# A change to a kernel

A Trainium2 kernel in raw Bass for eight cores. Each change is traced through the code before it is run; then its result is given, and at the end why.

## The inputs

From the reference program:

~~~python
D_MODEL = 1024
BATCH = 16
SEQ = 2048
DEPTH = 2
HEAD_DIM_A = 64
N_HEADS_A = 6
D_A = N_HEADS_A * HEAD_DIM_A
HEAD_DIM_B = 96
N_HEADS_B = 4
D_B = N_HEADS_B * HEAD_DIM_B
POOL_WINDOWS = (2, 4, 8, 16)
N_GROUPS_C = len(POOL_WINDOWS)
GROUP_DIM_C = 64
D_C = N_GROUPS_C * GROUP_DIM_C
D_MIX = D_A + D_B + D_C
D_IN = 2 * D_A + 2 * D_B + D_C
CONV_WIDTH = 31
CHUNK = 128
D_FF = ((8 * D_MODEL // 3 + 255) // 256) * 256
RMS_EPS = 1e-6
LN_EPS = 1e-5
kernel_name = "hybrid_conv_gmlp_pool_block"
def setup_inputs(seed: int = 0) -> dict:
    key = jax.random.key(seed)
    ks = jax.random.split(key, 20)
    n = lambda k, shape, s: jax.random.normal(k, shape, jnp.float32) * s
    L = DEPTH
    return {
        "x": n(ks[0], (BATCH, SEQ, D_MODEL), 1.0),
        "norm1_g": 1.0 + n(ks[1], (L, D_MODEL), 0.02),
        "w_in": n(ks[2], (L, D_MODEL, D_IN), D_MODEL ** -0.5),
        "conv_w": n(ks[3], (L, CONV_WIDTH, D_A), CONV_WIDTH ** -0.5),
        "conv_b": n(ks[4], (L, D_A), 0.01),
        "conv_ln_g": 1.0 + n(ks[5], (L, D_A), 0.02),
        "conv_ln_b": n(ks[6], (L, D_A), 0.01),
        "w_pw": n(ks[7], (L, D_A, D_A), D_A ** -0.5),
        "sg_ln_g": 1.0 + n(ks[8], (L, D_B), 0.02),
        "sg_ln_b": n(ks[9], (L, D_B), 0.01),
        "w_s": n(ks[10], (L, N_HEADS_B, CHUNK, CHUNK), CHUNK ** -0.5),
        "b_s": 1.0 + n(ks[11], (L, N_HEADS_B, CHUNK), 0.02),
        "w_pool": n(ks[12], (L, N_GROUPS_C, GROUP_DIM_C, GROUP_DIM_C), GROUP_DIM_C ** -0.5),
        "pool_scale": 1.0 + n(ks[13], (L, D_C), 0.02),
        "w_out": n(ks[14], (L, D_MIX, D_MODEL), D_MIX ** -0.5),
        "norm2_g": 1.0 + n(ks[15], (L, D_MODEL), 0.02),
        "w_gate_up": n(ks[16], (L, D_MODEL, 2 * D_FF), D_MODEL ** -0.5),
        "w_down": n(ks[17], (L, D_FF, D_MODEL), D_FF ** -0.5),
        "final_g": 1.0 + n(ks[18], (D_MODEL,), 0.02),
    }
~~~

## The kernel

This version passes the check below. Parts that the changes do not touch are left out, as marked.

~~~python
from collections import deque
import numpy as np
import concourse.bass as bass
import concourse.mybir as mybir
from concourse.bass_utils import run_bass_kernel_spmd
F32 = mybir.dt.float32
BF16 = mybir.dt.bfloat16
AF = mybir.ActivationFunctionType
ALU = mybir.AluOpType
D = 1024
S = 2048
NT = 512
NJ = S // NT
DA = 384
DB = 384
DC = 256
# ... lines 17 to 21 left out
NBLK = S // TB
NI = 8
NG = DA // NI
# ... lines 25 to 55 left out
class Prog:
# ... lines 57 to 61 left out
    def buf(self, *key, rng=None, grp=None):
# ... lines 63 to 74 left out
        elif rng is not None:
            assert b.rng == rng, (key, b.rng, rng)
        return b
    def add(self, engname, fn, reads=(), writes=(), dma=False, final=False):
        e = self.eng[engname]
        deps = {}
        def need(tok):
            if tok is None:
                return
            k, v = tok
            if deps.get(k, 0) < v:
                deps[k] = v
        for b in reads:
            need(b.w)
            for o in b.ov:
                need(o.w)
        for b in writes:
            need(b.w)
            for t in b.r.items():
                need(t)
            for o in b.ov:
                need(o.w)
                for t in o.r.items():
                    need(t)
        if dma:
# ... lines 100 to 104 left out
            if prev:
                need((k, prev))
# ... lines 107 to 122 left out
        e.ops.append((fn, waits, tok, dma))
        ws = set(id(b) for b in writes)
        for b in writes:
            b.w = tok
            b.r = {}
        for b in reads:
# ... lines 129 to 134 left out
    def emit(self, nc):
        keys = set()
        for e in self.eng.values():
            for fn, waits, tok, dma in e.ops:
                keys.add(tok[0])
                for k, v in waits:
                    keys.add(k)
# ... lines 142 to 145 left out
        with nc.Block() as block:
            def mk(e):
                def body(eh):
                    for fn, waits, tok, dma in e.ops:
# ... lines 150 to 152 left out
                        ins.then_inc(sems[tok[0]], 16 if dma else 1)
# ... lines 154 to 167 left out
def build_program(nseq=2, depth=2):
    nc = bass.Bass("TRN2", target_bir_lowering=False)
    P = Prog()
    L = depth
    def din(name, shape):
        return nc.dram_tensor(name, list(shape), F32, kind="ExternalInput").ap()
    x_d = din("x", [nseq, S, D])
    w_a_d = din("w_a", [L, 128, 8, 2 * DA])
    w_uv_d = din("w_uv", [L, 128, 8, 2 * DB])
    w_z_d = din("w_z", [L, 128, 8, DC])
    conv_t_d = din("conv_t", [L, 128, NG * ND * TB])
    conv_b_d = din("conv_b", [L, 32, DA])
    w_pw_d = din("w_pw", [L, 128, 3, DA])
    sg_ln_g_d = din("sg_ln_g", [L, DB])
    sg_ln_b_d = din("sg_ln_b", [L, DB])
    w_s_d = din("w_s", [L, 128, 4, 128])
    w_pool_d = din("w_pool", [L, 128, 2, 128])
    w_out_d = din("w_out", [L, 128, 8, D])
    w_gu_d = din("w_gate_up", [L, NF // 2, 128, 2, 8, 256])
    w_down_d = din("w_down", [L, 128, NF, D])
    pv_d = din("pvec", [128, L, NPV])
    final_g_d = din("final_g", [D])
    out_d = nc.dram_tensor("out", [nseq, S, D], F32, kind="ExternalOutput").ap()
    wod = [nc.dram_tensor("wod%d" % i, [128, 5, D], BF16, kind="Internal").ap() for i in range(L)]
    yd = [nc.dram_tensor("yd%d" % i, [S, DA], BF16, kind="Internal").ap() for i in range(2)]
# ... lines 193 to 215 left out
    pv = alloc("pv", [128, L, NPV], F32)
# ... lines 217 to 221 left out
    r1 = alloc("r1", [128, 16], F32)
    r2 = alloc("r2", [128, 16], F32)
# ... lines 224 to 236 left out
        def b(self, *tag, lo=0, n=None, grp=None):
            n = self.nb - lo if n is None else n
            return B(self.name, *tag, rng=(self.off + lo, self.off + lo + n), grp=grp)
# ... lines 240 to 245 left out
    woB = AT("woB", 12288, [128, 2, D], BF16)
    xb = [AT("xb%d" % j, 28672 + 8192 * j, [128, 8, NT], BF16) for j in range(NJ)]
    h2T = [AT("h2T%d" % j, 28672 + 8192 * j, [128, 8, NT], BF16) for j in range(NJ)]
    ybT = [AT("ybT%d" % j, 28672 + 8192 * j, [128, 3, NT], BF16) for j in range(NJ)]
    yc = [AT("yc%d" % j, 28672 + 8192 * j + 4096, [128, 2, NT], BF16) for j in range(NJ)]
# ... lines 251 to 258 left out
    pp = AT("pp", 94208, [128, 4, DC], BF16)
    y2 = AT("y2", 98304, [128, NBLK + 2, NG], BF16)
# ... lines 261 to 265 left out
    vconv = AT("vconv", 120000, [128, NG, ND, TB], BF16)
    ug = AT("ug", 110784, [128, 4, DB], BF16)
    vg = AT("vg", 113856, [128, 4, DB], F32)
    vn2 = [AT("vn%d" % i, (120000, 126144)[i], [128, 4, DB], BF16) for i in range(2)]
    ybt = AT("ybt", 123072, [128, 4, DB], BF16)
    sgB = AT("sgB", 129216, [128, 2, DB], F32)
    sqa = [AT("sqa%d" % i, (129216, 130240, 131264, 133056)[i], [128, NT], BF16) for i in range(4)]
    cb32 = AT("cb32", 132288, [32, DA], BF16)
    wpf = AT("wpf", 96256, [128, 2, 128], F32)
# ... lines 275 to 281 stand in the diff
    osA = [AT("osA%d" % i, o, [128, D], F32) for i, o in enumerate((114688, 118784, 122880, 86016, 90112))]
    osB = [AT("osB%d" % i, o, [128, D], F32) for i, o in enumerate((77824, 81920, 86016, 90112, 104640))]
    osF = [AT("osF%d" % i, 28672 + 4096 * i, [128, D], F32) for i in range(8)]
    quads = [nc.alloc_psum_tensor("quad%d" % i, [128, 2048], F32) for i in range(2)]
    banks = [quads[i // 4][:, 512 * (i % 4):512 * (i % 4) + 512] for i in range(8)]
    bank_rr = [0]
    def next_bank():
        for _ in range(8):
            i = bank_rr[0] % 8
# ... lines 291 to 303 left out
    def dma(q, out, in_, reads=(), writes=(), final=False):
        return P.add(q, lambda e, out=out, in_=in_: e.dma_start(out=out, in_=in_), reads=reads, writes=writes,
                     dma=True, final=final)
    def mm(out, pairs, reads, writes, first=True, last=True):
# ... lines 308 to 313 left out
        return P.add("tensor", fn, reads=reads, writes=writes)
    def mms(groups, reads, writes):
# ... lines 316 to 322 left out
        return P.add("tensor", fn, reads=reads, writes=writes)
    def transposes(items, reads, writes):
# ... lines 325 to 329 left out
        return P.add("tensor", fn, reads=reads, writes=writes)
    def act_op(out, in_, func, reads, writes, scale=None, bias=None):
        def fn(e, out=out, in_=in_, func=func, scale=scale, bias=bias):
            kw = {}
            if scale is not None:
                kw["scale"] = scale
            if bias is not None:
                kw["bias"] = bias
            return e.activation(out=out, in_=in_, func=func, **kw)
        return P.add("scalar", fn, reads=reads, writes=writes)
    def vec(fn, reads, writes):
        return P.add("vector", fn, reads=reads, writes=writes)
    def pool(fn, reads, writes):
        return P.add("gpsimd", fn, reads=reads, writes=writes)
    def tt(out, in0, in1, op, reads, writes, eng="vector"):
        return P.add(eng, lambda e, out=out, in0=in0, in1=in1, op=op: e.tensor_tensor(out=out, in0=in0, in1=in1, op=op),
                     reads=reads, writes=writes)
    def ts(out, in0, s1, s2, op0, op1, reads, writes, eng="vector"):
# ... lines 348 to 351 left out
        return P.add(eng, fn, reads=reads, writes=writes)
    def stt(out, in0, scalar, in1, op0, op1, reads, writes):
        return vec(lambda e, out=out, in0=in0, scalar=scalar, in1=in1, op0=op0, op1=op1:
                   e.scalar_tensor_tensor(out=out, in0=in0, scalar=scalar, in1=in1, op0=op0, op1=op1),
                   reads=reads, writes=writes)
    bg = deque()
    lo = deque()
    nq = deque()
    hq = deque()
    done = set()
    def push(fn, tag=None, q=None):
        (bg if q is None else q).append((fn, tag))
    def pop(q):
        fn, tag = q.popleft()
        fn()
        if tag is not None:
            done.add(tag)
    pace = [0, 1, 1]
    def tick(n=1):
        for _ in range(n):
            if bg:
                pop(bg)
        pace[0] += 1
        if lo and pace[0] % pace[2] < pace[1]:
            pop(lo)
    def need(tag):
        while tag not in done:
            pop(bg)
    def need_lo(tag):
        while tag not in done:
            pop(lo)
    def pop_h():
        fn, tag, cond = hq[0]
        if cond is not None and cond not in done:
            return False
        hq.popleft()
        fn()
        if tag is not None:
            done.add(tag)
        return True
    def need_h(tag):
# ... lines 393 to 404 stand in the diff
        while lo:
            pop(lo)
    bC = B("consts")
    bPV = B("pv")
    def pvc(l, i):
        return pv[:, l, i:i + 1]
    def bxT(k, j):
        return B("xT", k, j)
    def bxb(j, k):
# ... lines 414 to 418 left out
    def x_dma(s, j, eng="sync"):
        for q in range(4):
            tb = 4 * j + q
            xs = xstage[min(s, 1)][j][q]
            dma(eng, xs[:], x_d[s, tb * 128:(tb + 1) * 128, :], [], [xs.b()])
    def load_w_a(l):
        dma("gpsimd", w_a[:, :, DA:2 * DA], w_a_d[l, :, :, DA:2 * DA], [], [w_a.b(1, grp="w_a")])
        dma("gpsimd", w_a[:, :, 0:DA], w_a_d[l, :, :, 0:DA], [], [w_a.b(0, grp="w_a")])
    def load_w_rest(s, l):
        dma("gpsimd", w_uv[:, :, DB:2 * DB], w_uv_d[l, :, :, DB:2 * DB], [], [w_uv.b(1, grp="w_uv")])
        dma("gpsimd", w_uv[:, :, 0:DB], w_uv_d[l, :, :, 0:DB], [], [w_uv.b(0, grp="w_uv")])
        dma("gpsimd", w_z[:], w_z_d[l], [], [w_z.b()])
        if s == 0:
            dma("gpsimd", w_pw[:], w_pw_d[l], [], [B("w_pw")])
        dma("gpsimd", wsT[:], w_s_d[l], [], [B("wsT")])
# ... lines 434 to 436 left out
    def load_conv(l):
        dma("gpsimd", vconv[:].rearrange("p g d t -> p (g d t)"), conv_t_d[l], [], [vconv.b()])
    def wo_b(i, h):
        if i == 3:
            return woB.b()
        return woA.b(i, h, lo=(0, 6144, 10240)[i], n=(6144, 4096, 2048)[i], grp="wo%d" % i)
    def load_wo(s, l):
        ha = [wo_b(0, 0), wo_b(0, 1)]
        hc = [wo_b(1, 0), wo_b(1, 1)]
        if s == 0:
            dma("gpsimd", woA[:, 0:3, :], w_out_d[l, :, 0:3, :], [], ha)
            dma("sync", wpf[:], w_pool_d[l], [], [wpf.b()])
            dma("gpsimd", woA[:, 3:5, :], w_out_d[l, :, 3:5, :], [], hc)
        else:
            dma("sync", woA[:, 0:3, :], wod[l][:, 0:3, :], [B("wod", l, 0)], ha)
            dma("sync", woA[:, 3:5, :], wod[l][:, 3:5, :], [B("wod", l, 1)], hc)
        dma("gpsimd", woA[:, 5, :], w_out_d[l, :, 5, :], [], [wo_b(2, 0)])
    def fuse_a(h):
        hs = slice(512 * h, 512 * h + 512)
        got = []
        for ci in range(3):
            bk, bb = next_bank()
            mm(bk[:], [(w_pw[:, mk, ci * 128:(ci + 1) * 128], woA[:, mk, hs]) for mk in range(3)],
               [B("w_pw"), wo_b(0, h)], [bb])
            got.append((bk, bb))
        for ci, (bk, bb) in enumerate(got):
            act_op(woA[:, ci, hs], bk[:], AF.Copy, [bb], [wo_b(0, h)])
    def fuse_c(l, h):
        hs = slice(512 * h, 512 * h + 512)
        if h == 0:
            for m in range(2):
                ts(wpl[:, m, :], wpf[:, m, :], pvc(l, PV_PS + m), None, ALU.mult, None, [wpf.b(), bPV], [B("wpl")])
        got = []
        for m in range(2):
            bk, bb = next_bank()
            mm(bk[:], [(wpl[:, m, :], woA[:, 3 + m, hs])], [B("wpl"), wo_b(1, h)], [bb])
            got.append((bk, bb))
        for m, (bk, bb) in enumerate(got):
            act_op(woA[:, 3 + m, hs], bk[:], AF.Copy, [bb], [wo_b(1, h)])
    def keep_wo(l):
        dma("sync", wod[l][:, 0:3, :], woA[:, 0:3, :], [wo_b(0, 0), wo_b(0, 1)], [B("wod", l, 0)])
        dma("sync", wod[l][:, 3:5, :], woA[:, 3:5, :], [wo_b(1, 0), wo_b(1, 1)], [B("wod", l, 1)])
    def ring_b(slot, h):
        return ring[slot][h].b()
    def load_ring(l, fp, slot):
        for h in range(2):
            dma("gpsimd", ring[slot][h][:], w_gu_d[l, fp, :, h], [], [ring_b(slot, h)])
    def wd_t(ci):
        return wd1 if ci == len(CHUNKS) - 1 else wd0
    def load_wd(l, ci):
        f0, nf = CHUNKS[ci]
        dma("gpsimd", wd_t(ci)[:, 0:nf, :], w_down_d[l, :, f0:f0 + nf, :], [], [bwd(ci)])
    def bwd(ci):
        return wd_t(ci).b()
    x_dma(0, 0)
    pool(lambda e: e.memset(identF[:], 1.0), [], [bC])
    pool(lambda e: e.affine_select(out=identF[:], in_=identF[:], pattern=[[-1, 128]], compare_op=ALU.is_equal,
                                   fill=0.0, base=0, channel_multiplier=1), [bC], [bC])
    pool(lambda e: e.tensor_copy(out=identb[:], in_=identF[:]), [bC], [bC])
    pool(lambda e: e.memset(onesb[:], 1.0), [], [bC])
    pool(lambda e: e.memset(mhalf[:], -0.5), [], [bC])
# ... lines 498 to 505 stand in the diff
                                   fill=0.0, base=0, channel_multiplier=1), [bC2], [bC2])
    pool(lambda e: e.affine_select(out=M8[:], in_=M8[:], pattern=[[TB, NI]], compare_op=ALU.is_ge,
# ... lines 508 to 513 stand in the diff
                              allow_small_or_imprecise_dtypes=True), [], [B("bw")])
        T = dF[:, 0, :]
        for g, w in enumerate((2, 4, 8, 16)):
            pool(lambda e, w=w: e.memset(T, 1.0 / w), [], [bC3])
            pool(lambda e: e.affine_select(out=T, in_=T, pattern=[[1, 128]], compare_op=ALU.is_ge, fill=0.0,
                                           base=0, channel_multiplier=-1), [bC3], [bC3])
            pool(lambda e, w=w: e.affine_select(out=T, in_=T, pattern=[[-1, 128]], compare_op=ALU.is_ge, fill=0.0,
                                                base=w - 1, channel_multiplier=1), [bC3], [bC3])
            tt(band[:, g, :], T, identF[:], ALU.subtract, [bC, bC3], [bC3], eng="gpsimd")
            pool(lambda e, w=w, g=g: e.memset(bandp[:, g, :], 1.0 / w), [], [bC3])
# ... lines 524 to 527 left out
    def band_vec():
        bb_ = B("bw")
        for g, w in enumerate((2, 4, 8, 16)):
            ts(bw[:, g, :], bw[:, g, :], float(w), None, ALU.min, None, [bb_], [bb_])
        vec(lambda e: e.reciprocal(out=bw, in_=bw), [bb_], [bb_])
        for g, w in enumerate((2, 4, 8, 16)):
            ts(bw[:, g, :], bw[:, g, :], 1.0 / w, None, ALU.subtract, None, [bb_], [bb_])
        pool(lambda e: e.affine_select(out=bw, in_=bw, pattern=[[0, 4], [1, 32]], compare_op=ALU.is_ge, fill=0.0,
                                       base=0, channel_multiplier=-1), [bb_], [bb_])
    def band_fin():
        bb_ = B("bw")
# ... lines 539 to 545 stand in the diff
        def sq(k):
            i = sq_rr[0] % len(sqa)
            sq_rr[0] += 1
            sqs[k] = i
            act_op(sqa[i][:], xT[:, k, jc(j)], AF.Square, [bxT(k, j)], [sqa[i].b()])
        def add(p):
            a, b = sqs[2 * p], sqs[2 * p + 1]
            tt(sqr[p % 2][:], sqa[a][:], sqa[b][:], ALU.add, [sqa[a].b(), sqa[b].b()], [B("sqr", p % 2)])
        def stat(p):
            if p == 0:
                st["bk"], st["bb"] = next_bank()
            bk, bb = st["bk"], st["bb"]
            def fn(e, bk=bk, p=p):
                ins = None
                for q in range(4):
                    ins = e.matmul(bk[:, q:q + 1], sqr[p % 2][:, q * 128:(q + 1) * 128], ocS[:, 0:1],
                                   start=(p == 0 and q == 0), stop=(p == 3), skip_group_check=True)
# ... lines 563 to 569 stand in the diff
                       scale=pvc(l, PV_G1 + k))
        def fin():
# ... lines 572 to 591 stand in the diff
            bk, bb = next_bank()
            transposes([(bk[:, q * 128:(q + 1) * 128], xs[q][:, k * 128:(k + 1) * 128], identF[:])
                        for q in range(4)], [xs[q].b() for q in range(4)] + [bC], [bb])
            if k % 2 == 0:
                act_op(xT[:, k, jc(j)], bk[:], AF.Copy, [bb], [bxT(k, j)])
            else:
                vec(lambda e, bk=bk, k=k: e.tensor_copy(out=xT[:, k, jc(j)], in_=bk[:]), [bb], [bxT(k, j)])
        for k in range(8):
            push(lambda k=k: f(k))
    def fin_store(s, j, stages):
        br = B("r", "rF", j)
        def f(q, hf):
# ... lines 604 to 612 left out
            if hf == 1:
                dma("sync", out_d[s, tb * 128:(tb + 1) * 128, :], os_[:],
                    [os_.b(0, lo=0, n=2048), os_.b(1, lo=2048, n=2048)], [], final=True)
        for q in range(4):
            for hf in range(2):
                push(lambda q=q, hf=hf: f(q, hf))
    def pre(s, j):
        if s > 0:
            fin_store(s - 1, j, osA if j < 2 else osB)
# ... lines 622 to 628 stand in the diff
        return y2.b(u, i, lo=(2 + 32 * u) * NG * 2, n=32 * NG * 2, grp="y2")
    def toep_b(b, i):
        return toep.b(b, i, lo=3072 * b, n=3072, grp="toep")
    def xc_b(b):
        return [xc.b(b, 0, lo=0, n=12288, grp="xc"), xc.b(b, 1, lo=61440, n=12288, grp="xc")]
    xcv = xc[:, :, 0:3072].rearrange("p h (t c) -> p h t c", c=DA)
    def xct(t):
        return xcv[:, t // 8, t % 8, :]
    def A(s, l, j, n=1):
        need(("r1", s, l, j))
        yt = ytok[j % 2]
        for q in range(4):
            tc_ = slice(q * 128, (q + 1) * 128)
            rc = r1[:, 4 * j + q:4 * j + q + 1]
            br = B("r", "r1", j)
            rd = [bxb(j, k) for k in range(8)]
            bk, bb = next_bank()
            mm(bk[:, 0:DA], [(xb[j][:, k, tc_], w_a[:, k, DA:2 * DA]) for k in range(8)],
               rd + [w_a.b(1, grp="w_a")], [bb])
# ... lines 648 to 661 stand in the diff
            [yt.b(q, lo=768 * q, n=768) for q in range(4)], [byd])
        src = ydt.rearrange("(b t) (i g) -> i t b g", t=TB, i=NI)
# ... lines 664 to 674 stand in the diff
                    if i % 2 == 0:
                        ts(o, v, M8[:, i:i + 1], None, ALU.mult, None, [vconv.b(), bC2], wr)
                    else:
                        act_op(o, v, AF.Copy, [vconv.b(), bC2], wr, scale=M8[:, i:i + 1])
                push(f, None, lo)
    def cb_load(l):
        dma("sync", cbf[:], conv_b_d[l], [], [cbf.b()])
    def cb_closures(l):
        bf, br_, bm, bo = cbf.b(), cbr.b(), cbm.b(), cb32.b()
        def f0():
            vec(lambda e: e.tensor_copy(out=cbm[:], in_=cbf[:]), [bf], [bm])
            ts(cb32[:], cbm[:], identF[0:32, 0:1], None, ALU.mult, None, [bm, bC], [bo])
            tt(cbr[:], cbf[:], cbm[:], ALU.subtract, [bf, bm], [br_])
        def f1():
            vec(lambda e: e.tensor_copy(out=cbm[:], in_=cbr[:]), [br_], [bm])
            stt(cb32[:], cbm[:], identF[0:32, 1:2], cb32[:], ALU.mult, ALU.add, [bm, bC, bo], [bo])
            tt(cbr[:], cbr[:], cbm[:], ALU.subtract, [br_, bm], [br_])
        def f2():
            vec(lambda e: e.tensor_copy(out=cbm[:], in_=cbr[:]), [br_], [bm])
            stt(cb32[:], cbm[:], identF[0:32, 2:3], cb32[:], ALU.mult, ALU.add, [bm, bC, bo], [bo])
        push(f0, None, lo)
        push(f1, None, lo)
        push(f2, None, lo)
    def conv(mid):
        def ev(bk, bb, b):
            act_op(xcv[:, :, :, 32 * b:32 * b + 32], bk[:].rearrange("p (c h t) -> p h t c", h=2, t=8), AF.Copy,
                   [bb], xc_b(b))
        held = []
        for b in range(12):
            bk, bb = next_bank()
            def fn(e, bk=bk, b=b):
# ... lines 706 to 708 left out
                for gp in range(4):
                    g = 4 * b + gp
                    for d in range(ND):
                        ins = e.matmul(bk[:, gp * 128:(gp + 1) * 128], y2[:, 2 - d:2 - d + NBLK, g],
# ... lines 713 to 715 left out
            P.add("tensor", fn, reads=[y2b(-1, 0)] + [y2b(u, i) for u in range(NJ) for i in range(NI)] +
                  [toep_b(b, i) for i in range(NI)] + [cb32.b(), bC], writes=[bb])
# ... lines 718 to 722 left out
            tick(2)
            if b == 5:
                mid()
    def lna_closures(s, l):
        bst = [B("bna", i) for i in range(4)]
        allx = [x for b in range(12) for x in xc_b(b)]
        def stats(t):
            ti = t % 4
            vec(lambda e: e.bn_stats(out=bna[:, ti, 0:6], in_=xct(t)), allx, [bst[ti]])
            vec(lambda e: e.bn_aggr(out=bna[:, ti, 8:10], in_=bna[:, ti, 0:6]), [bst[ti]], [bst[ti]])
        def fin():
            ts(bna[:, :, 10], bna[:, :, 9], LN_EPS, None, ALU.add, None, bst, bst)
# ... lines 735 to 737 left out
        def app(t):
            ti = t % 4
            if ti == 3:
                act_op(xct(t), xct(t), AF.Identity, [bst[ti]] + allx, [B("xh", t)],
# ... lines 742 to 745 left out
        for tq in range(4):
            for ti in range(4):
                push(lambda t=4 * tq + ti: stats(t), None, lo)
            push(fin, None, lo)
            for ti in range(4):
                push(lambda t=4 * tq + ti: app(t), ("lna", s, l, tq) if ti == 3 else None, lo)
    def lnt(s, l, ct):
        need_lo(("lna", s, l, 3))
        allx = [x for b in range(12) for x in xc_b(b)]
        qk, qb = next_quad()
        for tq in range(4):
            transposes([(qk[:, (4 * tq + ti) * 128:(4 * tq + ti + 1) * 128],
                         xct(4 * tq + ti)[:, ct * 128:(ct + 1) * 128], identF[:]) for ti in range(4)],
                       [B("xh", 4 * tq + ti) for ti in range(4)] + allx + [bC], [qb[tq]])
        for j in range(NJ):
            act_op(silT[:, ct, j * NT:(j + 1) * NT].rearrange("p (b t) -> p b t", t=TB),
                   qk[:].rearrange("p (t b) -> p b t", t=TB)[:, 32 * j:32 * j + 32, :], AF.Silu, qb + [bPV],
                   [silT.b(ct, j, lo=4096 * ct + 1024 * j, n=1024)], scale=pvc(l, PV_LNG + ct), bias=pvc(l, PV_LNB + ct))
            tick()
    def V(s, l, j, qs=range(4)):
        def vstat(q):
            bst = B("bnv")
            vec(lambda e: e.bn_stats(out=bnv[:, q * 6:q * 6 + 6], in_=vg[:, q, :]),
                [vg.b(q, lo=1536 * q, n=1536)], [bst])
            vec(lambda e: e.bn_aggr(out=bnv[:, 24 + 2 * q:26 + 2 * q], in_=bnv[:, q * 6:q * 6 + 6]), [bst], [bst])
        rd = [bxb(j, k) for k in range(8)] + [w_uv.b(1, grp="w_uv")]
        br = B("r", "r1", j)
        for q in qs:
            bk, bb = next_bank()
            mm(bk[:, 0:DB], [(xb[j][:, k, q * 128:(q + 1) * 128], w_uv[:, k, DB:2 * DB]) for k in range(8)], rd, [bb])
            act_op(vg[:, q, :], bk[:, 0:DB], AF.Gelu, [bb, br], [vg.b(q, lo=1536 * q, n=1536)],
                   scale=r1[:, 4 * j + q:4 * j + q + 1])
            tick(2)
            push(lambda q=q: vstat(q))
            tick(1)
# ... lines 781 to 784 left out
        def pw():
            mvv = bnv[:, 24:32].rearrange("p (q t) -> p q t", t=2)
            ts(bnv[:, 32:36], mvv[:, :, 1], LN_EPS, None, ALU.add, None, [bst], [bst])
# ... lines 788 to 792 left out
        def ap2(q):
            stt(vn[:, q, :], vg[:, q, :], bnv[:, 32 + q:33 + q], sgB[:, 1, :], ALU.mult, ALU.add,
                [vg.b(q, lo=1536 * q, n=1536), bst, sgB.b(1, grp="sgB")], [vn.b(q, lo=768 * q, n=768)])
        push(pw)
        for q in range(4):
            push(lambda q=q: ap1(q))
        for q in range(4):
            push(lambda q=q: ap2(q), ("vn", s, l, j) if q == 3 else None)
    def U(s, l, j, qs=range(4)):
        rd = [bxb(j, k) for k in range(8)] + [w_uv.b(0, grp="w_uv")]
        br = B("r", "r1", j)
        for q in qs:
            bk, bb = next_bank()
            mm(bk[:, 0:DB], [(xb[j][:, k, q * 128:(q + 1) * 128], w_uv[:, k, 0:DB]) for k in range(8)], rd, [bb])
            act_op(ug[:, q, :], bk[:, 0:DB], AF.Gelu, [bb, br], [ug.b(q, lo=768 * q, n=768)],
                   scale=r1[:, 4 * j + q:4 * j + q + 1])
            tick(3)
    def SP(s, l, j):
        need(("vn", s, l, j))
        vn = vn2[j % 2]
        for h in range(4):
            hc = slice(96 * h, 96 * h + 96)
            bk, bb = next_bank()
            mm(bk[:, 0:DB].rearrange("p (q d) -> p q d", q=4), [(wsT[:, h, :], vn[:, :, hc])],
# ... lines 817 to 822 stand in the diff
            bv = bk.bitcast(BF16)
# ... lines 824 to 831 stand in the diff
    def Z(s, l, j):
        i = j % 2
        br = B("r", "r1", j)
        rd = [bxb(j, k) for k in range(8)] + [w_z.b()]
        for q in range(4):
            rc = r1[:, 4 * j + q:4 * j + q + 1]
            bk, bb = next_bank()
            mm(bk[:, 0:DC], [(xb[j][:, k, q * 128:(q + 1) * 128], w_z[:, k, :]) for k in range(8)], rd, [bb])
            act_op(zh[i][:, q, :], bk[:, 0:DC], AF.Copy, [bb, br], [zb(zh, i, q)], scale=rc)
            stt(zl[i][:, q, :], bk[:, 0:DC], rc, zh[i][:, q, :], ALU.mult, ALU.subtract, [bb, br, zb(zh, i, q)],
                [zb(zl, i, q)])
            tick(2)
    def ZB(s, l, j):
        i = j % 2
        for h in range(2):
# ... lines 847 to 858 left out
                                (o[0:32, 0, :], bandp[:, g, :], zl[1 - i][:, 3, gc])]
                    else:
                        seq += [(o[0:32, 0, :], bandc[:, 0, g, :], zh[i][:, 0, gc]),
                                (o[0:32, 0, :], bandc[:, 1, g, :], zh[i][:, 0, gc]),
                                (o[0:32, 0, :], bandc[:, 0, g, :], zl[i][:, 0, gc])]
                    for n, (out, l_, r_) in enumerate(seq):
                        ins = e.matmul(out, l_, r_, start=(n == 0), stop=(n == len(seq) - 1), skip_group_check=True)
                return ins
            rd = [zb(z, i, q) for z in (zh, zl) for q in range(4)]
# ... lines 868 to 882 stand in the diff
        for n in range(8):
            nc_ = slice(n * 128, (n + 1) * 128)
            bk, bb = next_bank()
            pairs = [(woA[:, 5, nc_], ybT[j][:, 0, :])] + [(woB[:, i, nc_], ybT[j][:, 1 + i, :]) for i in range(2)]
            pairs += [(woA[:, 3 + i, nc_], yc[j][:, i, :]) for i in range(2)]
            pairs += [(woA[:, i, nc_], silT[:, i, jt]) for i in range(3)]
            mm(bk[:], pairs, [silT.b(i, j, lo=4096 * i + 1024 * j, n=1024) for i in range(3)] +
               [ybT[j].b(), yc[j].b(), wo_b(2, 0), wo_b(3, 0), wo_b(0, n // 4), wo_b(1, n // 4)], [bb])
            tt(xT[:, n, jc(j)], xT[:, n, jc(j)], bk[:], ALU.add, [bxT(n, j), bb], [bxT(n, j)])
            tick_n(2)
    def norm2(s, l, j):
        norm_closures(s, l, j, r2, "r2", False)
        hold = {}
        br = B("r", "r2", j)
        def dia():
            for q in range(4):
                act_op(dF[:, q, :], identF[:], AF.Copy, [br, bC, bC3], [B("dF", q)], scale=r2[:, 4 * j + q:4 * j + q + 1])
# ... lines 900 to 907 left out
        hq.append((dia, None, ("r2", s, l, j)))
# ... lines 909 to 914 left out
    def FFN(s, l, after):
        cnt = [0]
        for ci, (f0, nf) in enumerate(CHUNKS):
            last = ci + 1 == len(CHUNKS)
            if ci == 0:
                order = [(fi, j) for j in range(NJ) for fi in range(2)]
                order += [(fi, j) for fi in range(2, nf) for j in range(NJ)]
            else:
                order = [(fi, j) for fi in range(nf) for j in range(NJ)]
            for oi, (fi, j) in enumerate(order):
                f = f0 + fi
                fp, half = f // 2, f % 2
                slot = fp % NRING
                fc = slice(half * 128, half * 128 + 128)
                need_h(("h2", s, l, j))
# ... lines 930 to 943 stand in the diff
                    after()
            order = [(n, j) for j in range(NJ) for n in range(8)] if last else \
                    [(n, j) for n in range(8) for j in range(NJ)]
            for n, j in order:
                bk, bb = next_bank()
                mm(bk[:], [(wd_t(ci)[:, fi, n * 128:(n + 1) * 128], act[:, fi, jc(j)]) for fi in range(nf)],
                   [act_b(fi, j) for fi in range(nf)] + [bwd(ci)], [bb])
                tt(xT[:, n, jc(j)], xT[:, n, jc(j)], bk[:], ALU.add, [bxT(n, j), bb], [bxT(n, j)])
                if last:
                    if n == 7:
                        if l + 1 < L:
                            norm_closures(s, l + 1, j, r1, "r1", True)
                        else:
                            norm_closures(s, l, j, rF, "rF", False)
                            if s + 1 == nseq:
# ... lines 959 to 968 stand in the diff
                        x_dma(s + 1, 0)
                        x_dma(s + 1, 1)
            if ci + 1 < len(CHUNKS):
                load_wd(l, ci + 1)
    for s in range(nseq):
        for l in range(L):
            if l == 0:
                if s == 0:
                    pre(0, 0)
# ... lines 978 to 1005 stand in the diff
                A(s, l, 0)
                toep_closures()
# ... lines 1008 to 1017 stand in the diff
            U(s, l, 0)
            conv(lambda s=s, l=l: V(s, l, 1))
            load_wo(s, l)
            lna_closures(s, l)
            pace[1], pace[2] = 2, 3
# ... lines 1023 to 1028 stand in the diff
                    V(s, l, j + 2)
# ... lines 1030 to 1050 stand in the diff
                WO(s, l, j)
                norm2(s, l, j)
            nxt = None
            if l + 1 < L:
                nxt = l + 1
            elif s + 1 < nseq:
                nxt = 0
            def after(s=s, l=l, nxt=nxt):
                load_wd(l, 0)
                if nxt is not None:
                    load_w_a(nxt)
                    load_w_rest(s if nxt else s + 1, nxt)
            FFN(s, l, after)
    drain()
    assert not bg and not lo and not nq and not hq
# ... lines 1066 to 1129 left out
~~~

## The check

Each version is built for the chip and then run in the instruction-level simulator with its race detector on. The run must end, and the outputs must be finite and agree with the reference within bounds. A version can fail by a data race, a semaphore race, a deadlock, NaN or inf, wrong values, a read of memory that it has not written, or a refusal by the build. The simulator fills memory that was never written with NaN and refuses most reads of bytes that still belong to an earlier tile.

## Change 1, to the kernel above

~~~diff
--- before.py
+++ after.py
@@ -275,7 +275,7 @@
     cbf = AT("cbf", 124608, [32, DA], F32)
     cbr = AT("cbr", 126144, [32, DA], F32)
     cbm = AT("cbm", 127680, [32, DA], BF16)
-    XSO = [[45056, 61440, 77824, 12288], [45056, 61440, 45056, 61440]]
+    XSO = [[45056, 61440, 77824, 61440], [45056, 61440, 45056, 61440]]
     xstage = [[[AT("xst%d_%d_%d" % (h, j, q), XSO[h][j] + 4096 * q, [128, D], F32) for q in range(4)]
                for j in range(NJ)] for h in range(min(2, nseq))]
     gFB = AT("gFB", 94208, [128, D], F32)
@@ -393,12 +393,15 @@
         while tag not in done:
             if not hq or not pop_h():
                 pop(nq)
-    def tick_n(n):
+    tn = [0]
+    def tick_n(n, m=3):
+        tn[0] += 1
+        for _ in range(m // 2 + (m % 2) * (tn[0] % 2)):
+            if nq:
+                pop(nq)
         for _ in range(n):
             if not hq or not pop_h():
                 break
-        if nq:
-            pop(nq)
     def drain():
         while bg:
             pop(bg)
@@ -498,8 +501,8 @@
     pool(lambda e: e.memset(ocS[:], 1.0 / 1024.0), [], [bC])
     load_w_a(0)
     dma("sync", pv[:], pv_d, [], [bPV])
-    for j0 in range(1, NJ):
-        x_dma(0, j0)
+    x_dma(0, 1, "gpsimd")
+    x_dma(0, 2, "gpsimd")
     bC2 = B("consts2")
     pool(lambda e: e.memset(M8[:], 1.0), [], [bC2])
     pool(lambda e: e.affine_select(out=M8[:], in_=M8[:], pattern=[[-TB, NI]], compare_op=ALU.is_ge,
@@ -508,6 +511,7 @@
                                    fill=0.0, base=TB - 1, channel_multiplier=-1), [bC2], [bC2])
     bC3 = B("consts3")
     load_conv(0)
+    load_w_rest(0, 0)
     bw = dF[:, 1, :].rearrange("p (g t) -> p g t", g=4)
     def band_pool():
         pool(lambda e: e.iota(bw, [[0, 4], [1, 32]], base=1, channel_multiplier=0,
@@ -539,7 +543,7 @@
         vec(lambda e: e.tensor_copy(out=bandc[:, 0], in_=bw), [bb_], [bC3])
         tt(bandc[:, 1], bw, bandc[:, 0], ALU.subtract, [bb_, bC3], [bC3])
     sq_rr = [0]
-    def norm_closures(s, l, j, rt, kind, with_xb):
+    def norm_closures(s, l, j, rt, kind, with_xb, xbv=False):
         st = {}
         sqs = {}
         br = B("r", kind, j)
@@ -563,7 +567,7 @@
                 return ins
             P.add("tensor", fn, reads=[B("sqr", p % 2), bC], writes=[bb])
         def mkxb(k):
-            if k % 2 == 0:
+            if xbv or k % 2 == 0:
                 ts(xb[j][:, k, :], xT[:, k, jc(j)], pvc(l, PV_G1 + k), None, ALU.mult, None, [bxT(k, j), bPV], [bxb(j, k)])
             else:
                 act_op(xb[j][:, k, :], xT[:, k, jc(j)], AF.Copy, [bxT(k, j), bPV], [bxb(j, k)],
@@ -572,20 +576,19 @@
             ts(rt[:, 4 * j:4 * j + 4], st["bk"][:, 0:4], RMS_EPS, None, ALU.add, None, [st["bb"]], [br])
             pool(lambda e: e.tensor_tensor(out=rt[:, 4 * j:4 * j + 4], in0=rt[:, 4 * j:4 * j + 4],
                                            in1=mhalf[:, 0:4], op=ALU.pow), [br, bC], [br])
-        def step(p):
-            if p >= 2:
-                stat(p - 2)
-            if p < 4:
-                for k in (2 * p, 2 * p + 1):
-                    if with_xb:
-                        mkxb(k)
-                    sq(k)
-            if 1 <= p <= 4:
-                add(p - 1)
-            if p == 5:
+        def step(i):
+            if i >= 5 and i % 2 == 1:
+                stat((i - 5) // 2)
+            if i < 8:
+                if with_xb:
+                    mkxb(i)
+                sq(i)
+            if i >= 3 and i % 2 == 1 and i <= 9:
+                add((i - 3) // 2)
+            if i == 11:
                 fin()
-        for p in range(6):
-            push(lambda p=p: step(p), (kind, s, l, j) if p == 5 else None, nq if kind == "r2" else None)
+        for i in range(12):
+            push(lambda i=i: step(i), (kind, s, l, j) if i == 11 else None, nq if kind == "r2" else None)
     def x_tr(s, j):
         xs = xstage[min(s, 1)][j]
         def f(k):
@@ -622,7 +625,11 @@
         x_tr(s, j)
         if s > 0 and j < 2:
             push(lambda: x_dma(s, j + 2))
-        norm_closures(s, 0, j, r1, "r1", True)
+        if s == 0 and j == 1:
+            push(lambda: x_dma(0, 3))
+        if j == 3:
+            push(lambda: None, ("x3", s))
+        norm_closures(s, 0, j, r1, "r1", True, s == 0 or j >= 2)
     def y2b(u, i):
         if u < 0:
             return y2.b("h", n=2 * 2 * NG)
@@ -648,14 +655,14 @@
             sg = sig[q % 2]
             act_op(sg[:], bk[:, 0:DA], AF.Sigmoid, [bb, br], [sg.b()], scale=rc)
             tick(n)
-            tick(n)
+            tick(1)
             bk, bb = next_bank()
             mm(bk[:, 0:DA], [(xb[j][:, k, tc_], w_a[:, k, 0:DA]) for k in range(8)],
                rd + [w_a.b(0, grp="w_a")], [bb])
             stt(yt[:, q, :], bk[:, 0:DA], rc, sg[:], ALU.mult, ALU.mult, [bb, br, sg.b()],
                 [yt.b(q, lo=768 * q, n=768)])
             tick(n)
-            tick(n)
+            tick(1)
         ydt = yd[s % 2]
         byd = B("yd", s % 2, j)
         dma("sync", ydt[j * NT:(j + 1) * NT, :].rearrange("(q p) c -> p q c", p=128), yt[:],
@@ -664,11 +671,13 @@
         for i in range(NI):
             dma("sync", y2[TB * i:TB * (i + 1), 2 + 32 * j:2 + 32 * (j + 1), :], src[i, :, 32 * j:32 * (j + 1), :],
                 [byd], [y2b(j, i)])
-    def toep_closures():
+    def toep_closures(guard=None):
         gs = NG // 3
-        for part in range(3):
+        for part in ((2, 0, 1) if guard else (0, 1, 2)):
             for i in range(NI):
                 def f(part=part, i=i):
+                    if guard and part < 2:
+                        need(guard)
                     o = toep[:, part * gs:(part + 1) * gs, :, i, :]
                     v = vconv[:, part * gs:(part + 1) * gs, :, :]
                     wr = [toep_b(b, i) for b in range(4 * part, 4 * part + 4)]
@@ -817,6 +826,11 @@
                [vn.b(q, lo=768 * q, n=768) for q in range(4)] + [B("wsT")], [bb])
             stt(ybt[:, :, hc], bk[:, 0:DB].rearrange("p (q d) -> p q d", q=4), pvc(l, PV_BS + h), ug[:, :, hc],
                 ALU.add, ALU.mult, [bb, bPV] + [ug.b(q, lo=768 * q, n=768) for q in range(4)], [ybt.b()])
+    def evict(out, in_, reads, writes, j):
+        if j + 1 < NJ:
+            act_op(out, in_, AF.Copy, reads, writes)
+        else:
+            vec(lambda e: e.tensor_copy(out=out, in_=in_), reads, writes)
     def TR(s, l, j):
         for cts in ((0, 1), (2,)):
             bk, bb = next_bank()
@@ -824,8 +838,8 @@
             transposes([(bv[:, (ct - cts[0]) * 512 + q * 128:(ct - cts[0]) * 512 + (q + 1) * 128],
                          ybt[:, q, ct * 128:(ct + 1) * 128], identb[:]) for ct in cts for q in range(4)],
                        [ybt.b(), bC], [bb])
-            act_op(ybT[j][:, cts[0]:cts[-1] + 1, :].rearrange("p c t -> p (c t)"), bv[:, 0:512 * len(cts)], AF.Copy,
-                   [bb], [ybT[j].b()])
+            evict(ybT[j][:, cts[0]:cts[-1] + 1, :].rearrange("p c t -> p (c t)"), bv[:, 0:512 * len(cts)],
+                  [bb], [ybT[j].b()], j)
             tick(1)
     def zb(tl, i, q):
         return tl[i].b(q, lo=512 * q, n=512)
@@ -868,15 +882,15 @@
             if j > 0:
                 rd += [zb(zh, 1 - i, 3), zb(zl, 1 - i, 3)]
             P.add("tensor", fn, reads=rd + [bC3], writes=[bb])
-            act_op(pp[:, :, 128 * h:128 * h + 128].rearrange("p q (g c) -> p g q c", g=2),
-                   bk[:].rearrange("p (g q c) -> p g q c", g=2, q=4), AF.Copy, [bb], [pp.b()])
+            evict(pp[:, :, 128 * h:128 * h + 128].rearrange("p q (g c) -> p g q c", g=2),
+                  bk[:].rearrange("p (g q c) -> p g q c", g=2, q=4), [bb], [pp.b()], j)
             tick(1)
     def PT(s, l, j):
         bk, bb = next_bank()
         bv = bk.bitcast(BF16)
         transposes([(bv[:, m * 512 + q * 128:m * 512 + (q + 1) * 128], pp[:, q, 128 * m:128 * m + 128], identb[:])
                     for m in range(2) for q in range(4)], [pp.b(), bC], [bb])
-        act_op(yc[j][:].rearrange("p m t -> p (m t)"), bv[:, 0:1024], AF.Copy, [bb], [yc[j].b()])
+        evict(yc[j][:].rearrange("p m t -> p (m t)"), bv[:, 0:1024], [bb], [yc[j].b()], j)
         tick(1)
     def WO(s, l, j):
         jt = slice(j * NT, (j + 1) * NT)
@@ -930,14 +944,14 @@
                 rdh = [bh2(j, k) for k in range(8)]
                 kg, bg_ = next_bank()
                 mm(kg[:], [(ring[slot][0][:, k, fc], h2T[j][:, k, :]) for k in range(8)], rdh + [ring_b(slot, 0)], [bg_])
-                tick_n(3)
+                tick_n(3, 4)
                 ku, bu = next_bank()
                 mm(ku[:], [(ring[slot][1][:, k, fc], h2T[j][:, k, :]) for k in range(8)], rdh + [ring_b(slot, 1)], [bu])
                 t = tsil[cnt[0] % 2]
                 cnt[0] += 1
                 act_op(t[:], kg[:], AF.Silu, [bg_], [t.b()])
                 tt(act[:, fi, jc(j)], t[:], ku[:], ALU.mult, [t.b(), bu], [act_b(fi, j)])
-                tick_n(3)
+                tick_n(3, 4)
                 if (oi + 1) % 8 == 0 and fp + NRING < NF // 2:
                     load_ring(l, fp + NRING, slot)
                 if ci == 0 and oi == 7:
@@ -959,10 +973,7 @@
                                 fin_store(s, j, osF)
                             elif j < 2:
                                 pre(s + 1, j)
-                    if l + 1 == L:
-                        tick(2)
-                    elif n % 2 == 1:
-                        tick(1)
+                    tick(3 if l + 1 == L else 1)
                 if last and n == 0 and j == 0 and l + 1 == L:
                     dma("sync", gFB[:], final_g_d.partition_broadcast(128), [], [gFB.b()])
                     if s + 1 < nseq:
@@ -978,28 +989,25 @@
                     need(("r1", 0, 0, 0))
                     band_pool()
                     pre(0, 1)
-                    A(s, l, 0)
+                    A(s, l, 0, 2)
                     band_vec()
                     pre(0, 2)
-                    A(s, l, 1)
+                    A(s, l, 1, 2)
                     band_fin()
                     need(("r1", 0, 0, 2))
                     pre(0, 3)
                 else:
                     pre(s, 2)
-                    pre(s, 3)
-                    A(s, l, 0, 2)
+                    A(s, l, 0, 4)
                     need(("r1", s, 0, 1))
                     load_conv(0)
-                    A(s, l, 1, 2)
-                    need(("r1", s, 0, 3))
+                    pre(s, 3)
+                    A(s, l, 1, 4)
+                    need(("r1", s, 0, 2))
                 cb_load(l)
-                toep_closures()
+                toep_closures(("x3", s))
                 cb_closures(l)
-                A(s, l, 2)
-                if s == 0:
-                    need(("r1", 0, 0, 3))
-                    load_w_rest(0, 0)
+                A(s, l, 2, 3)
             else:
                 load_conv(l)
                 cb_load(l)
@@ -1008,10 +1016,10 @@
                 cb_closures(l)
                 A(s, l, 1)
                 A(s, l, 2)
+            pool(lambda e: e.memset(y2[:, 0:2, :], 0.0), [], [y2b(-1, 0)])
+            A(s, l, 3)
             dma("sync", sgB[:, 0, :], sg_ln_g_d[l].partition_broadcast(128), [], [sgB.b(0, grp="sgB")])
             dma("sync", sgB[:, 1, :], sg_ln_b_d[l].partition_broadcast(128), [], [sgB.b(1, grp="sgB")])
-            pool(lambda e: e.memset(y2[:, 0:2, :], 0.0), [], [y2b(-1, 0)])
-            A(s, l, 3)
             drain()
             mask_ws()
             V(s, l, 0)
@@ -1023,6 +1031,10 @@
             for j in range(NJ):
                 if j > 0:
                     U(s, l, j)
+                    if s == 0 and j + 1 == NJ:
+                        fuse_c(l, 0)
+                        fuse_c(l, 1)
+                        keep_wo(l)
                     ZB(s, l, j - 1)
                 SP(s, l, j)
                 if j + 2 < NJ:
@@ -1030,21 +1042,17 @@
                 Z(s, l, j)
                 if s == 0 and j in (1, 2):
                     fuse_a(j - 1)
+                if j + 1 == NJ:
+                    dma("gpsimd", woB[:], w_out_d[l, :, 6:8, :], [], [wo_b(3, 0)])
+                    pace[1], pace[2] = 1, 1
+                    lnt(s, l, 0)
                 TR(s, l, j)
                 if j > 0:
                     PT(s, l, j - 1)
-            dma("gpsimd", woB[:], w_out_d[l, :, 6:8, :], [], [wo_b(3, 0)])
-            pace[1], pace[2] = 1, 1
-            lnt(s, l, 0)
+            lnt(s, l, 1)
             ZB(s, l, NJ - 1)
-            if s == 0:
-                fuse_c(l, 0)
-            lnt(s, l, 1)
+            lnt(s, l, 2)
             PT(s, l, NJ - 1)
-            if s == 0:
-                fuse_c(l, 1)
-                keep_wo(l)
-            lnt(s, l, 2)
             for fp in range(NRING):
                 load_ring(l, fp, fp)
             for j in range(NJ):
~~~

### Trace

1. The hunks, in order.
- XSO[0][3] moves from 12288 to 61440, the slot of stage 1.
- `tick_n` pops nq first, m/2 times on average.
- x_dma(0,1) and x_dma(0,2) go to gpsimd; x_dma(0,3) becomes a closure. `load_w_rest(0,0)` moves to the start.
- norm goes from 6 to 12 steps (`sqa`, `sqr`, stat bank); `xbv` puts xb on vector.
- A's ticks become n+1+n+1. `toep_closures` gets a guard and the order 2, 0, 1.
- `evict` uses vector for j=3 in TR, ZB and PT.
- FFN: `tick_n(3, 4)`; tick 3, or 1 per group.
- s=1: pre(s,3) comes after A(0), and only r1 of 2 is needed before A(2). sgB loads follow A(3); the halo memset precedes it.
- fuse_c, keep_wo, the woB load and lnt(0) move into j=3; lnt(1) and lnt(2) precede ZB(3) and PT(3).

2. Stage 3 for s=0 occupies 61440..77824, as stage 1 does. Does it overwrite stage 1 unread? In `pre(0,1)` the eight x_tr closures are pushed first, then `push(lambda: x_dma(0, 3))`. bg is FIFO, so the eight transposes are traced first. The xst tiles carry `rng`, and `add` takes every `o.w` and `o.r` of overlaps for a write. x_tr(0,3) is pushed only by pre(0,3), after A(0,0,1). pre(0,1) has 8+1+12 = 21 and A(0) pops up to (2+1)*2*4 = 24, so the load is already traced. Written before read, and ordered.

3. Early `load_w_rest(0,0)`: w_uv and w_z took part in the old reason for waiting, stage 3 at 12288..28672. That stage has left. `mask_ws()` still runs after drain. The exact offsets of w_uv, w_z, w_pw and wsT are left out. The gpsimd loads of x are F32 to F32, legal on that queue, and no two DMAs rely on queue order, because the waits come from `need`.

4. Norm steps. sq(i) runs at step i, slot i%4. add(0) runs at step 3 after sq(3), reading slots 0 and 1; sq(4) reuses slot 0 one step later. add(1) at step 5 reads slots 2, 3, and sq(6) comes next. add(3) at step 9 reads 2, 3. `sqr[0]`: add(0) at 3, stat(0) at 5, add(2) at 7. `sqr[1]`: add(1) at 5, stat(1) at 7 before add(3) at 9. stat(3) and fin are both at 11. Every pair is read before reuse.

5. The stat bank now lives from step 5 to step 11. Can eight `next_bank` calls fall between? The inside of next_bank is left out, so assume a plain rotation.
- FFN, l+1<L: one pop and one bank per group gives 6 calls, under 8.
- A: at least 2 pops per bank, about 3 calls.
- WO: odd calls of tick_n pop 2, even ones 1. Steps 0,1 / 2 / 3,4 / 5 / 6,7 / 8 / 9,10 / 11 over n=0..7: four later mm banks. In hq, assuming nine entries per j (the lines are partly unseen), 2 go at n=7 and 2 each at n=0,1,2, leaving one after step 5. Total 5.
- FFN ci=0: step 5 in call 3, step 11 in call 6; three banks.
The bank is not handed out again in any of these.

6. r1/rF norms use bg and r2 norms use nq, sharing `sq_rr`. `need_h(("h2", s, l, j))` empties nq's r2 work in chunk 0, while bg norms arrive in the last chunk. No mixing.

7. Does osA or osB of s=1 hit A's tiles, now that pacing changed? Counting closures in the last FFN chunk: j=0 n=7 pushes 12+29 = 41, and 24 pops later 17 remain; +41-24 = 34; +12-24 = 22; +12-3 = 31. The last 31 are rF(3), rF(2) and seven steps of r1(1,0,1). Every fin_store into osA is thus traced before A(1,0,0), as are stage 1's transposes. pre(1,2) adds 28, giving 59; A(0) pops (4+1)*2*4 = 40, leaving 19, so fin_store(0,2) is out. `need(("r1", s, 0, 1))` is met and load_conv at 120000 follows the osA users.

8. pre(1,3) adds 8+8+1+12 = 29, so 48; A(1) pops 40, leaving 8, all norm steps. Toep part 2 is unguarded: could it be overwritten by osB at 86016 or 90112, or destroy gFB at 94208? toep's base is left out; wherever it lies, fin_store(0,3) and x_tr(1,3) are traced before toep_closures is called.
osB[4] at 104640 covers y2 columns for j=2 and 3 (y2 base 98304, 3072 bytes per j, j=2 from 104640). A(1,0,2) and A(1,0,3) fill these after fin_store(0,3) was traced. That closes too.

9. s=0 toep: part 2 runs first, after `need(("r1", 0, 0, 2))`, so stage 2 (77824..94208) has been read. Parts 0 and 1 call `need(guard)`, which pops bg until ("x3", 0), pushed behind x_tr(0,3). Stage 3 at 61440 has been read by then. Recursion from tick into pop is harmless, since entries are removed before being run. Layer 1 passes no guard.

10. sgB 129216..132288 overlaps sqa0..2. With r1(3) no longer forced before A(2), the old sgB load place would be unsafe. It now follows A(3), whose `need` finishes r1(3). cb32 132288..133056 lies between sqa2's end and sqa3, so cb closures may interleave with sq. The halo memset covers 98304..98496, next to gFB's end at 98304.

11. Tail of the mixing stage. woB 12288..16384 is loaded at j=3, after U(3), after V(3), which ran at j=1, and after Z(3); any w_uv or w_z reader there is traced already. fuse_a ran for h=0,1 at j=1,2, so keep_wo at j=3 saves finished columns after both fuse_c calls. wpf 96256 lies above pp's end 96256. WO reads woA afterwards only.
lnt(0) calls need_lo on lna 3. silT's, zh's and zl's places are left out, so whether lnt(1) before ZB(3), or lnt(2) before PT(3), covers live bytes cannot be read from print; a 12288-byte silT would fit in dead y2 (12480 bytes). No printed overlap shows a loss.

12. `evict` on vector: one PSUM source, SBUF bf16 output, three free dims at most. The Trainium skill's PSUM page allows VectorE to read any dtype there. Bank buffers `bb` order it against TensorE and ScalarE. mkxb on vector reads SBUF with a pointer scalar, the form already used for even k.

13. Deadlock: every wait is on a token of an op traced earlier, and each engine emits in trace order, so no cycle forms. tick_n pops leave leftovers to need_h.

14. No fault is found. The riskiest new access is stage 3 sharing 61440 with stage 1 and toep, closed by the push after x_tr and by `need(guard)`; next come osB against y2, closed by the counts of 40 pops. The unseen offset of silT is the remaining doubt. The forecast is a pass.

Verdict before the run: it passes the check (chance of passing: 84 in 100).

### Result

The version passed the check. It also gave the right result on a Trainium2 chip.

## Why change 1 passed

A near version read memory that it had not written, or went out of bounds:

~~~text
RuntimeError: Attempt to read data for sbuf tensor sqa0_118 (id: 81) accessed memory that's potentially conflicting with
  - sgB_117 (line 235, 
~~~

From that version to this one:

~~~diff
--- before.py
+++ after.py
@@ -656,5 +656,5 @@
             act_op(sg[:], bk[:, 0:DA], AF.Sigmoid, [bb, br], [sg.b()], scale=rc)
             tick(n)
-            tick(n)
+            tick(1)
             bk, bb = next_bank()
             mm(bk[:, 0:DA], [(xb[j][:, k, tc_], w_a[:, k, 0:DA]) for k in range(8)],
@@ -663,5 +663,5 @@
                 [yt.b(q, lo=768 * q, n=768)])
             tick(n)
-            tick(n)
+            tick(1)
         ydt = yd[s % 2]
         byd = B("yd", s % 2, j)
@@ -974,5 +974,5 @@
                             elif j < 2:
                                 pre(s + 1, j)
-                    tick(2 if l + 1 == L else 1)
+                    tick(3 if l + 1 == L else 1)
                 if last and n == 0 and j == 0 and l + 1 == L:
                     dma("sync", gFB[:], final_g_d.partition_broadcast(128), [], [gFB.b()])
@@ -990,8 +990,8 @@
                     band_pool()
                     pre(0, 1)
-                    A(s, l, 0)
+                    A(s, l, 0, 2)
                     band_vec()
                     pre(0, 2)
-                    A(s, l, 1)
+                    A(s, l, 1, 2)
                     band_fin()
                     need(("r1", 0, 0, 2))
@@ -999,14 +999,14 @@
                 else:
                     pre(s, 2)
-                    A(s, l, 0, 2)
+                    A(s, l, 0, 4)
                     need(("r1", s, 0, 1))
                     load_conv(0)
                     pre(s, 3)
-                    A(s, l, 1)
+                    A(s, l, 1, 4)
                     need(("r1", s, 0, 2))
                 cb_load(l)
                 toep_closures(("x3", s))
                 cb_closures(l)
-                A(s, l, 2)
+                A(s, l, 2, 3)
             else:
                 load_conv(l)
@@ -1017,8 +1017,8 @@
                 A(s, l, 1)
                 A(s, l, 2)
+            pool(lambda e: e.memset(y2[:, 0:2, :], 0.0), [], [y2b(-1, 0)])
+            A(s, l, 3)
             dma("sync", sgB[:, 0, :], sg_ln_g_d[l].partition_broadcast(128), [], [sgB.b(0, grp="sgB")])
             dma("sync", sgB[:, 1, :], sg_ln_b_d[l].partition_broadcast(128), [], [sgB.b(1, grp="sgB")])
-            pool(lambda e: e.memset(y2[:, 0:2, :], 0.0), [], [y2b(-1, 0)])
-            A(s, l, 3)
             drain()
             mask_ws()
~~~

The easiest break is `sqa0` against `sgB`: both start at 129216. When `A(s, l, 2)` begins for s=0, bg holds the 21 closures of `pre(0, 3)`: 8 transposes, 1 marker and 12 norm steps.

In the near version `A(s, l, 2)` popped 4 per q, 16 in all, leaving norm steps 7 to 11. The `sgB` loads were then traced before `A(s, l, 3)`. Step 7 calls `add(2)`, which reads slots 0 and 1, written by `sq(4)` and `sq(5)` before those loads. The load therefore replaced live squares, and the message names exactly a read of `sqa0` that conflicts with `sgB`. `add` in `Prog` orders overlapping accesses by trace order, so it kept this bad order.

Two lines now prevent it. `A(s, l, 2, 3)` pops up to 32, enough for 21 (and for the 8 left at s=1). Independently, the `sgB` loads follow `A(s, l, 3)`, whose `need(("r1", s, l, j))` finishes every norm step first. The deciding rule comes from the code: a tile's last read must be traced before an overlapping tile's write. The message confirms it.

The trace in hindsight. The forecast was right. Step 10 decided it: `sgB` overlaps sqa0 to sqa2, and the `need` in `A(s, l, 3)` finishes r1(3) before the loads. Step 10 is false in "the old sgB load place would be unsafe": with this version's ticks, A(2) pops up to (3+1)*2*4 = 32 against 21 closures at s=0 and 8 at s=1, so the norm is finished there too. The old place fails with the near version's 16 pops. Step 14 ranks stage 3 at 61440 as riskiest, yet the near run broke at `sgB`. Steps 3, 5, 8 and 11 rested partly on left-out lines (offsets, the inside of `next_bank`, the hq entries); the pass settles their doubts for the simulator, and the chip gave the right result.

To carry over. When a change slows or splits queued closures, or moves a load whose tile overlaps their scratch, count the closures left at that load and look for a `need` before it that forces the last scratch read.
